# A change to a kernel

A Trainium2 kernel in Tile. Each change is traced through the code before it is run; then its result is given, and at the end why.

## The inputs

From the reference program:

~~~python
D_MODEL = 1024
BATCH = 1
SEQ = 256
DEPTH = 1
ATT_HEADS = 8
HEAD_DIM = 64
ATT_WIDTH = ATT_HEADS * HEAD_DIM
MOBA_BLOCK = 256
MOBA_TOPK = 3
Q_CHUNK = 64
ATT_SCALE = 1.0 / math.sqrt(HEAD_DIM)
SSM_WIDTH = D_MODEL // 2
SSM_GROUP = 16
SSM_GROUPS = SSM_WIDTH // SSM_GROUP
SSM_STATE = 64
DT_MIN = 1e-3
DT_MAX = 1e-1
D_FF = 2816
N_ADA = 9
EPS = 1e-6
NEG = -1e30
IN_SPLITS = [ATT_WIDTH, 2 * ATT_WIDTH, 3 * ATT_WIDTH, 3 * ATT_WIDTH + SSM_WIDTH,
             3 * ATT_WIDTH + SSM_WIDTH + D_MODEL]
IN_COLS = 3 * ATT_WIDTH + SSM_WIDTH + 2 * D_MODEL
kernel_name = "hybrid_moba_s5_macaron_adaln"
_first_inputs = setup_inputs
_narrow_inputs = setup_inputs
~~~

The reference program's inputs, by name, type and shape:

~~~text
x: float32 [1, 256, 1024]
c: float32 [1, 1024]
w_ada: float32 [1, 1024, 9216]
b_ada: float32 [1, 9216]
norm_ffn1: float32 [1, 1024]
w_ffn1_in: float32 [1, 1024, 5632]
w_ffn1_out: float32 [1, 2816, 1024]
norm_mix: float32 [1, 1024]
w_in: float32 [1, 1024, 4096]
lam_re: float32 [1, 32, 64]
lam_im: float32 [1, 32, 64]
log_dt: float32 [1, 32]
ssm_b_re: float32 [1, 32, 64, 16]
ssm_b_im: float32 [1, 32, 64, 16]
ssm_c_re: float32 [1, 32, 16, 64]
ssm_c_im: float32 [1, 32, 16, 64]
ssm_d: float32 [1, 512]
w_glu: float32 [1, 512, 512]
b_glu: float32 [1, 512]
w_br_att: float32 [1, 512, 1024]
w_br_ssm: float32 [1, 512, 1024]
w_out: float32 [1, 1024, 1024]
norm_ffn2: float32 [1, 1024]
w_ffn2_in: float32 [1, 1024, 5632]
w_ffn2_out: float32 [1, 2816, 1024]
norm_final: float32 [1024]
~~~

## The kernel

This version passes the check below.

~~~python
import math
from collections import deque
from contextlib import ExitStack
import concourse.bass as bass
import concourse.tile as tile
from concourse import mybir
from concourse._compat import with_exitstack
from concourse.masks import make_identity
F32 = mybir.dt.float32
F32R = mybir.dt.float32r
I32 = mybir.dt.int32
AF = mybir.ActivationFunctionType
ALU = mybir.AluOpType
S = 256
D = 1024
FF = 2816
KD = D // 128
NPAIR = FF // 256
HEADS = 8
SCALE = 0.125
EPS = 1e-6
MAGIC = 12582912.0
NC4 = S // 4
NRAW = 4
NSPLIT = 4
AHEAD = 3
FILL_DELAY = 4
PUMP = 2
HOLD = 2
KTILES = 7
@with_exitstack
def kernel_body(ctx, tc, T, out, dbg=None):
    nc = tc.nc
    ctx.enter_context(tc.manual_schedule())
    const = ctx.enter_context(tc.tile_pool(name="const", bufs=1))
    pool = ctx.enter_context(tc.tile_pool(name="pool", bufs=1))
    psum = ctx.enter_context(tc.tile_pool(name="psum", bufs=1, space=bass.MemoryType.PSUM))
    def bank(i):
        return psum.tile([128, 512], F32, tag=f"bank{i}", name=f"bank{i}")
    def sb(tag, shape, dt=F32, bufs=1, name=None):
        return pool.tile(shape, dt, tag=tag, name=name or tag, bufs=bufs)
    x, w_ada, w_in = T["x"], T["w_ada"][0], T["w_in"][0]
    NFF = FF // 128
    raw_items = []
    quanta = []
    def add_unit(view, srcs, halves):
        raw_items.append(("w", view, srcs))
        for f in halves:
            quanta.append((len(raw_items) - 1, f))
    def in_unit(w, c0):
        add_unit(
            [KD, 256], [(slice(None), w[:, c0:c0 + 256].rearrange("(k p) c -> p k c", p=128))],
            [lambda r: r[:, :, 0:128], lambda r: r[:, :, 128:256]],
        )
    def two_unit(w, c0, c1):
        add_unit(
            [KD, 256],
            [(slice(128 * i, 128 * i + 128), w[:, c:c + 128].rearrange("(k p) c -> p k c", p=128))
             for i, c in enumerate((c0, c1))],
            [lambda r: r[:, :, 0:128], lambda r: r[:, :, 128:256]],
        )
    def row_unit(w, k0):
        add_unit(
            [2, D], [(slice(None), w[k0 * 128:(k0 + 2) * 128, :].rearrange("(k p) c -> p k c", p=128))],
            [lambda r: r[:, 0:1, :], lambda r: r[:, 1:2, :]],
        )
    def ada_unit(v, j):
        raw_items.append(("a", [2, D], [(
            slice(None),
            w_ada[j * 256:(j + 1) * 256, v * D:(v + 1) * D].rearrange("(k p) c -> p k c", p=128),
        )], v, j))
    def ada_block(b):
        raw_items.append(("b", [KD, 256], [
            (slice(128 * n, 128 * n + 128),
             w_ada[:, v * D + b * 128:v * D + (b + 1) * 128].rearrange("(k p) c -> p k c", p=128))
            for n, v in enumerate((1, 0))
        ]))
    def ffn_plan(first):
        if first:
            pairs = [(j, j + 1) for j in range(first, NFF - 1, 2)] + [(NFF - 1,)]
            outs = [2, 4] + [2] * (len(pairs) - 3) + [4]
        else:
            pairs = [(j, j + 1) for j in range(0, NFF, 2)]
            outs = [0] + [2] * (len(pairs) - 1)
        plan, o = [], 0
        for p, n in zip(pairs, outs):
            plan.append(("in", p))
            for _ in range(n):
                plan.append(("out", o))
                o += 1
        while o < NFF - HOLD:
            plan.append(("out", o))
            o += 1
        return plan
    def ffn_units(w_gu, w_down, first, spread):
        spread = deque(spread)
        units = []
        if first:
            fc = first * 128
            for kb in range(KD):
                ada_block(kb)
                src = w_gu[kb * 128:(kb + 1) * 128, :].rearrange("p (g f) -> p g f", g=2)[:, :, 0:fc]
                add_unit([2, fc], [(slice(None), src)], [lambda r: r[:, 0:1, :], lambda r: r[:, 1:2, :]])
        for kind, a in ffn_plan(first) + [("out", o) for o in range(NFF - HOLD, NFF)]:
            if kind == "in":
                if len(a) == 2:
                    units.append(lambda a=a: in_unit(w_gu, a[0] * 128))
                    units.append(lambda a=a: in_unit(w_gu, FF + a[0] * 128))
                else:
                    units.append(lambda a=a: two_unit(w_gu, a[0] * 128, FF + a[0] * 128))
            elif a % 2 == 0:
                units.append(lambda a=a: row_unit(w_down, a))
        total, put, room = len(spread), 0, len(units) - 5
        for n, u in enumerate(units):
            u()
            while put < total and put * room < total * (n + 1):
                ada_unit(*spread.popleft())
                put += 1
    ffn_units(T["w_ffn1_in"][0], T["w_ffn1_out"][0], KTILES, [(v, j) for v in (2, 4, 3) for j in range(4)])
    for j in range(2):
        add_unit(
            [4, 512], [(slice(None), w_in[j * 512:(j + 1) * 512, 1024:1536].rearrange("(k p) c -> p k c", p=128))],
            [lambda r: r[:, 0:2, :], lambda r: r[:, 2:4, :]],
        )
    mix_ada = deque((v, j) for v in (5, 7, 6) for j in range(4))
    def mix_sprinkle(n=1):
        for _ in range(n):
            if mix_ada:
                ada_unit(*mix_ada.popleft())
    def quarter_units(w, n):
        for j in range(n):
            add_unit(
                [4, 512], [(slice(None), w[:, j * 512:(j + 1) * 512].rearrange("(k p) c -> p k c", p=128))],
                [lambda r: r[:, :, 0:256], lambda r: r[:, :, 256:512]],
            )
    for c0 in (1536, 1792, 0, 256, 512, 768):
        in_unit(w_in, c0)
    for j in range(8):
        in_unit(w_in, 2048 + 256 * j)
        mix_sprinkle()
    quarter_units(T["w_glu"][0], 1)
    quarter_units(T["w_br_att"][0], 2)
    quarter_units(T["w_br_ssm"][0], 2)
    for j in range(4):
        row_unit(T["w_out"][0], 2 * j)
        mix_sprinkle(2 if j < 2 else 0)
    assert not mix_ada
    ffn_units(T["w_ffn2_in"][0], T["w_ffn2_out"][0], 0, [(8, j) for j in range(4)])
    state = {"loaded": 0, "split": 0, "q": 0}
    done = set()
    raw_tiles = {}
    split_tiles = {}
    acc = {}
    pe_fill = deque()
    def load():
        while state["loaded"] < len(raw_items) and (state["loaded"] < NRAW or state["loaded"] - NRAW in done):
            i = state["loaded"]
            a, b = raw_items[i][1]
            r = sb("raw", [128, 2048], bufs=NRAW)[:, 0:a * b].rearrange("p (a b) -> p a b", a=a)
            for cs, src in raw_items[i][2]:
                nc.sync.dma_start(out=r[:, :, cs], in_=src)
            raw_tiles[i] = r
            state["loaded"] += 1
    def consume_ada(i):
        v, j = raw_items[i][3:]
        r = raw_tiles.pop(i)
        if j == 0:
            acc[v] = sb("acc", [128, D], bufs=2)
        a = acc[v]
        for k in range(2):
            cs = csil[:, 2 * j + k, 0:1]
            if j == 0 and k == 0:
                nc.vector.tensor_scalar(a, r[:, k, :], cs, None, op0=ALU.mult)
            else:
                nc.vector.scalar_tensor_tensor(out=a, in0=r[:, k, :], scalar=cs, in1=a, op0=ALU.mult, op1=ALU.add)
        if j == 3:
            ada_done(v)
    def finish(i):
        done.add(i)
        load()
    def run_ada(i):
        while i < len(raw_items) and raw_items[i][0] == "a" and i not in done:
            consume_ada(i)
            finish(i)
            i += 1
    def ensure_split(q):
        while state["split"] <= min(q, len(quanta) - 1):
            k = state["split"]
            i, view = quanta[k]
            if i not in raw_tiles:
                return
            r = view(raw_tiles[i])
            a, b = r.shape[1:]
            hi = sb("w_hi", [128, 1024], F32R, bufs=NSPLIT)[:, 0:a * b].rearrange("p (a b) -> p a b", a=a)
            lo = sb("w_lo", [128, 1024], F32R, bufs=NSPLIT)[:, 0:a * b].rearrange("p (a b) -> p a b", a=a)
            nc.scalar.copy(hi, r)
            nc.vector.tensor_tensor(out=lo, in0=r, in1=hi.bitcast(F32), op=ALU.subtract)
            split_tiles[k] = (hi, lo)
            state["split"] += 1
            if k + 1 == len(quanta) or quanta[k + 1][0] != i:
                raw_tiles.pop(i)
                finish(i)
                run_ada(i + 1)
    def fill(force=False):
        if pe_fill and (force or pe_fill[0][0] <= state["q"]):
            pe_fill.popleft()[1]()
    def nextq(ahead=AHEAD):
        q = state["q"]
        state["q"] += 1
        ensure_split(q + ahead)
        assert q in split_tiles
        return split_tiles.pop(q)
    def mm3(o, st, mv, first, last):
        nc.tensor.matmul(o, st[0], mv[0], start=first, stop=False)
        nc.tensor.matmul(o, st[0], mv[1], start=False, stop=False)
        nc.tensor.matmul(o, st[1], mv[0], start=False, stop=last)
    rows = [const.tile([n, 128], F32, name=f"rows{i}") for i, n in enumerate((8, 80, 56))]
    nc.scalar.dma_start(out=rows[0], in_=T["c"].rearrange("o (k p) -> (o k) p", p=128))
    nc.scalar.dma_start(out=rows[1][0:72, :], in_=T["b_ada"].rearrange("o (k p) -> (o k) p", p=128))
    nc.scalar.dma_start(out=rows[1][72:80, :], in_=T["norm_ffn1"].rearrange("o (k p) -> (o k) p", p=128))
    xn = [sb(f"ssm_G{t}", [128, D]) for t in range(2)]
    for t in range(2):
        nc.sync.dma_start(out=xn[t], in_=x[0, t * 128:(t + 1) * 128, :])
    load()
    def small_loads():
        r0 = 0
        for nm in ("lam_re", "lam_im"):
            nc.gpsimd.dma_start(out=rows[2][r0:r0 + 16, :], in_=T[nm][0].rearrange("(i g) p -> i (g p)", g=2))
            r0 += 16
        for nm, n in (("norm_mix", 8), ("norm_ffn2", 8), ("ssm_d", 4), ("b_glu", 4)):
            nc.gpsimd.dma_start(out=rows[2][r0:r0 + n, :], in_=T[nm].rearrange("o (k p) -> (o k) p", p=128))
            r0 += n
        nc.gpsimd.dma_start(out=ldt2, in_=T["log_dt"].rearrange("o (i g) -> (o g) i", g=2))
    ident = const.tile([128, 128], F32, name="ident")
    make_identity(nc, ident)
    ones = const.tile([128, 128], F32, name="ones")
    nc.vector.memset(ones, 1.0)
    one1 = ones[:, 0:1]
    mhalf = const.tile([128, 2], F32, name="mhalf")
    nc.vector.memset(mhalf, -0.5)
    csil = const.tile([128, KD, 32], F32, name="csil")
    nc.gpsimd.memset(csil, 0.0)
    xT = const.tile([128, KD, S], F32, name="xT")
    ldt2 = const.tile([2, 16], F32, name="ldt2")
    sel = const.tile([2, 2, 64], F32, name="sel")
    cols0 = const.tile([128, 80], F32, name="cols0")
    cols = const.tile([128, 56], F32, name="cols")
    bada = cols0[:, 0:72].rearrange("p (v k) -> p v k", k=KD)
    ldt = const.tile([128, 16], F32, name="ldt")
    norm_cols = {1: cols0[:, 72:80], 4: cols[:, 32:40], 7: cols[:, 40:48]}
    hbglu = const.tile([128, 4], F32, name="hbglu")
    dq = const.tile([128, 16], F32, name="dq")
    lam_r, lam_i = cols[:, 0:16], cols[:, 16:32]
    def small_inputs():
        p = bank(7)
        nc.tensor.transpose(p[:, 0:56], rows[2], ident[0:56, 0:56])
        nc.tensor.matmul(p[:, 64:80], sel.rearrange("k a b -> k (a b)"), ldt2, start=True, stop=True)
        nc.vector.tensor_copy(cols, p[:, 0:56])
        nc.vector.tensor_copy(ldt, p[:, 64:80])
        nc.vector.tensor_scalar(hbglu, cols[:, 52:56], 0.5, None, op0=ALU.mult)
        dv = dq.rearrange("p (j n) -> p j n", n=4)
        for n in range(4):
            nc.scalar.copy(dv[96:128, :, n], cols[32 * n:32 * n + 32, 48:52])
    ada = {v: const.tile([128, KD], F32, name=f"ada{v}") for v in range(9)}
    def ada_cols(v, p, ks):
        o, b = ada[v][:, ks], bada[:, v, ks]
        if v in norm_cols:
            nc.vector.scalar_tensor_tensor(out=o, in0=p, scalar=1.0, in1=b, op0=ALU.add, op1=ALU.add)
            nc.vector.tensor_tensor(out=o, in0=o, in1=norm_cols[v][:, ks], op=ALU.mult)
        else:
            nc.vector.tensor_tensor(out=o, in0=p, in1=b, op=ALU.add)
            if v % 3 == 2:
                nc.vector.tensor_scalar(o, o, 0.5, None, op0=ALU.mult)
    def ada_done(v):
        a = acc.pop(v)
        def do_cols():
            p = bank(3)
            for k in range(KD):
                nc.tensor.matmul(p[:, k:k + 1], a[:, k * 128:(k + 1) * 128], one1, start=True, stop=True)
            ada_cols(v, p[:, 0:KD], slice(0, KD))
        pe_fill.append((state["q"] + FILL_DELAY, do_cols))
    block_sb = {}
    def ada_block_mm(b):
        i = 2 * b
        r = raw_tiles.pop(i)
        p = bank(7)
        for k in range(KD):
            q = 32 * (k % 4)
            nc.tensor.matmul(
                p[q:q + 32, 0:256], csil[:, k, :], r[:, k, :], start=(k < 4), stop=(k >= 4), tile_position=(0, q)
            )
        finish(i)
        a = sb("acc", [128, 256], bufs=2)
        nc.scalar.copy(a, p[:, 0:256])
        block_sb[b] = a
    def ada_block_cols(b):
        a = block_sb.pop(b)
        p = bank(7)
        for n in range(2):
            nc.tensor.matmul(p[:, n:n + 1], a[:, n * 128:(n + 1) * 128], one1, start=True, stop=True)
        ks = slice(b, b + 1)
        ada_cols(1, p[:, 0:1], ks)
        ada_cols(0, p[:, 1:2], ks)
    def rstd_of(srcs):
        r = sb("rstd", [128, 4], bufs=2)
        for t in range(2):
            nc.vector.tensor_scalar(r[:, t:t + 1], srcs[t], 1.0 / D, EPS, op0=ALU.mult, op1=ALU.add)
        nc.gpsimd.tensor_tensor(out=r[:, 2:4], in0=r[:, 0:2], in1=mhalf, op=ALU.pow)
        return r[:, 2:4]
    def rstd_rows(r, p):
        for t in range(2):
            dg = sb("diag", [128, 128], bufs=2)
            nc.vector.tensor_scalar(dg, ident, r[:, t:t + 1], None, op0=ALU.mult)
            nc.tensor.matmul(p[:, t * 128:(t + 1) * 128], ones, dg, start=True, stop=True)
        return p[:, 0:S]
    def new_h():
        return sb("h_hi", [128, KD, S], F32R), sb("h_lo", [128, KD, S], F32R)
    def make_h(h, l, rb, ks):
        A, B = ada[3 * l + 1], ada[3 * l]
        pend = []
        def low():
            k, t = pend.pop(0)
            nc.vector.scalar_tensor_tensor(
                out=h[1][:, k, :], in0=t, scalar=B[:, k:k + 1], in1=h[0][:, k, :].bitcast(F32),
                op0=ALU.add, op1=ALU.subtract,
            )
        for k in ks:
            t = sb("h_t", [128, S], bufs=3)
            nc.vector.scalar_tensor_tensor(
                out=t, in0=xT[:, k, :], scalar=A[:, k:k + 1], in1=rb, op0=ALU.mult, op1=ALU.mult
            )
            nc.scalar.activation(h[0][:, k, :], t, AF.Identity, bias=B[:, k:k + 1])
            pend.append((k, t))
            if len(pend) > 1:
                low()
        while pend:
            low()
    def hk(h, k):
        return h[0][:, k, :], h[1][:, k, :]
    def tile_b(o, w, h, nk, c0=0):
        hi, lo = w
        for k in range(nk):
            mm3(o, (hi[:, k, c0:c0 + 128], lo[:, k, c0:c0 + 128]), hk(h, k), k == 0, k == nk - 1)
    def out_banks():
        bs = [bank(4 + j) for j in range(4)]
        return [bs[j // 2][:, (j % 2) * S:(j % 2) * S + S] for j in range(KD)]
    def proj_mm(ob, w, a, j, first, last):
        mm3_o = ob[j]
        wj = (w[0][:, 0, j * 128:(j + 1) * 128], w[1][:, 0, j * 128:(j + 1) * 128])
        nc.tensor.matmul(mm3_o, wj[0], a[0], start=first and j % 2 == 0, stop=False)
        nc.tensor.matmul(mm3_o, wj[0], a[1], start=False, stop=False)
        nc.tensor.matmul(mm3_o, wj[1], a[0], start=False, stop=last and j % 2 == 1)
    def proj_tail(ob, ws, acts, gate, first, each=None):
        sums = [bank(2), bank(3)]
        todo = deque()
        def col():
            j, sq = todo.popleft()
            for t in range(2):
                nc.tensor.matmul(
                    sums[t][:, 0:1], sq[:, t * 128:(t + 1) * 128], one1, start=(j == 0), stop=(j == KD - 1)
                )
            if each:
                each(j)
        for g in range(KD // 2):
            js = (2 * g, 2 * g + 1)
            for n in range(HOLD):
                for j in js:
                    proj_mm(ob, ws[n], acts[n], j, first and n == 0, n == HOLD - 1)
            while todo:
                col()
            for j in js:
                nc.vector.scalar_tensor_tensor(
                    out=xT[:, j, :], in0=ob[j], scalar=gate[:, j:j + 1], in1=xT[:, j, :], op0=ALU.mult, op1=ALU.add
                )
                sq = sb("h_t", [128, S], bufs=3)
                nc.scalar.activation(sq, xT[:, j, :], AF.Square)
                todo.append((j, sq))
            if g % 2 == 1:
                ensure_split(state["q"] + AHEAD - HOLD)
        while todo:
            col()
        return rstd_of([s[:, 0:1] for s in sums])
    def act_tile(g):
        return sb(f"a{g % 5}", [128, 2, 2, S], F32R)
    def ffn_evac(dst, pg, pu, n):
        s = sb("silu", [128, 2, S], bufs=1)[:, 0:n, :]
        nc.scalar.activation(s, pg, AF.Silu)
        f = sb("act_f", [128, 2, S], bufs=1)[:, 0:n, :]
        nc.vector.tensor_tensor(out=f, in0=s, in1=pu, op=ALU.mult)
        nc.scalar.copy(dst[:, :, 0, :], f)
        nc.vector.tensor_tensor(out=dst[:, :, 1, :], in0=f, in1=dst[:, :, 0, :].bitcast(F32), op=ALU.subtract)
    def ffn(h, gate, first, step, prepare=None, each=None):
        acts = {}
        ng = 0
        if first:
            for i in range(14):
                prepare(0, i)
            pb = [bank(b) for b in range(first)]
            for kb in range(KD):
                w = [nextq(1), nextq(0)]
                for n in range(2):
                    for b in range(first):
                        if kb + 1 < KD:
                            prepare(kb + 1, n * first + b)
                        elif n * first + b in (3, 7):
                            ensure_split(state["split"])
                        o = pb[b][:, n * S:(n + 1) * S]
                        hi, lo = (z[:, 0, b * 128:(b + 1) * 128] for z in w[n])
                        nc.tensor.matmul(o, hi, h[0][:, kb, :], start=(kb == 0 and n == 0), stop=False)
                        nc.tensor.matmul(o, hi, h[1][:, kb, :], start=False, stop=False)
                        nc.tensor.matmul(o, lo, h[0][:, kb, :], start=False, stop=(kb == KD - 1 and n == 1))
            for b in range(first):
                if b % 2 == 0:
                    at = act_tile(ng)
                    ng += 1
                d = at[:, b % 2:b % 2 + 1]
                p3 = pb[b].rearrange("p (a b) -> p a b", a=2)
                ffn_evac(d, p3[:, 0:1, :], p3[:, 1:2, :], 1)
                acts[b] = (d[:, 0, 0, :], d[:, 0, 1, :])
        ob = None
        start = not first
        for kind, a in ffn_plan(first):
            if kind == "in":
                pg, pu = bank(0), bank(1)
                for p in (pg, pu):
                    if start:
                        w = [nextq() for _ in a]
                        for k in range(KD):
                            for n in range(2):
                                hi, lo = w[n]
                                o = p[:, n * S:(n + 1) * S]
                                hs, ls = hk(h, k)
                                nc.tensor.matmul(o, hi[:, k, :], hs, start=(k == 0 and n == 0), stop=False)
                                nc.tensor.matmul(o, hi[:, k, :], ls, start=False, stop=False)
                                nc.tensor.matmul(o, lo[:, k, :], hs, start=False, stop=(k == KD - 1 and n == 1))
                        start = False
                        continue
                    for n in range(len(a)):
                        tile_b(p[:, n * S:(n + 1) * S], nextq(), h, KD)
                        step()
                at = act_tile(ng)
                ng += 1
                n = len(a)
                g3, u3 = (p.rearrange("p (a b) -> p a b", a=2)[:, 0:n, :] for p in (pg, pu))
                ffn_evac(at[:, 0:n], g3, u3, n)
                for i, j in enumerate(a):
                    acts[j] = (at[:, i, 0, :], at[:, i, 1, :])
            else:
                if ob is None:
                    ob = out_banks()
                w = nextq()
                for j in range(KD):
                    proj_mm(ob, w, acts[a], j, a == 0, False)
                step()
        ws = [nextq(ahead=NSPLIT - 1 - i) for i in range(HOLD)]
        return proj_tail(ob, ws, [acts[NFF - HOLD + i] for i in range(HOLD)], gate, False, each)
    P16 = [128, 16]
    ssm = {}
    prep_ok = [True]
    def small(name, shape=P16):
        return const.tile(list(shape), F32, name=name)
    scr_n = iter(range(1000))
    def tt(o, a, b, op):
        nc.vector.tensor_tensor(out=o, in0=a, in1=b, op=op)
    def stt(o, a, s, b, op0, op1):
        nc.vector.scalar_tensor_tensor(out=o, in0=a, scalar=s, in1=b, op0=op0, op1=op1)
    def ts1(o, a, s0, op0, s1=None, op1=None):
        if op1 is None:
            nc.vector.tensor_scalar(o, a, s0, None, op0=op0)
        else:
            nc.vector.tensor_scalar(o, a, s0, s1, op0=op0, op1=op1)
    def scratch(n):
        return [const.tile(P16, F32, name=f"scr{next(scr_n)}") for _ in range(n)]
    def exp_exact(o, a):
        t, k, r, p = scratch(4)
        ts1(r, a, 88.0, ALU.min, -87.0, ALU.max)
        yield
        ts1(t, r, 1.0 / math.log(2.0), ALU.mult, MAGIC, ALU.add)
        yield
        ts1(k, t, -MAGIC, ALU.add)
        yield
        stt(r, k, -0.693359375, r, ALU.mult, ALU.add)
        yield
        stt(r, k, 2.12194440e-4, r, ALU.mult, ALU.add)
        yield
        ts1(p, r, 1.0 / 5040, ALU.mult)
        yield
        for n in (720, 120, 24, 6, 2, 1):
            stt(p, p, 1.0 / n, r, ALU.add, ALU.mult)
            yield
        ts1(t, k, MAGIC + 127.0, ALU.add)
        yield
        nc.vector.tensor_scalar(t.bitcast(I32), t.bitcast(I32), 23, None, op0=ALU.logical_shift_left)
        yield
        stt(o, p, 1.0, t, ALU.add, ALU.mult)
        yield
    PI_A = 3.140625
    PI_B = 0.0009670257568359375
    PI_C = 6.277114152908325e-07
    def sincos(si, co, a):
        t, k, r, p, p2 = scratch(5)
        ts1(t, a, 1.0 / math.pi, ALU.mult, MAGIC, ALU.add)
        yield
        ts1(k, t, -MAGIC, ALU.add)
        yield
        stt(r, k, -PI_A, a, ALU.mult, ALU.add)
        ts1(t, k, 0.5, ALU.mult, MAGIC, ALU.add)
        yield
        stt(r, k, -PI_B, r, ALU.mult, ALU.add)
        ts1(t, t, -MAGIC, ALU.add)
        yield
        stt(r, k, -PI_C, r, ALU.mult, ALU.add)
        stt(k, t, -2.0, k, ALU.mult, ALU.add)
        yield
        tt(t, r, r, ALU.mult)
        tt(k, k, k, ALU.mult)
        yield
        ts1(p, t, 1.0 / math.factorial(13), ALU.mult)
        ts1(p2, t, -1.0 / math.factorial(14), ALU.mult)
        ts1(k, k, -2.0, ALU.mult, 1.0, ALU.add)
        yield
        for n in (12, 10, 8, 6, 4, 2):
            if n > 2:
                stt(p, p, (-1.0) ** ((n - 1) // 2) / math.factorial(n - 1), t, ALU.add, ALU.mult)
            stt(p2, p2, (-1.0) ** (n // 2) / math.factorial(n), t, ALU.add, ALU.mult)
            yield
        stt(p, p, 1.0, r, ALU.add, ALU.mult)
        stt(co, p2, 1.0, k, ALU.add, ALU.mult)
        yield
        tt(si, p, k, ALU.mult)
        yield
    def together(*gens):
        gens = list(gens)
        while gens:
            for g in list(gens):
                if next(g, gens) is gens:
                    gens.remove(g)
                else:
                    yield
    def cmul(o_r, o_i, a_r, a_i, b_r, b_i, tmp):
        tt(o_r, a_r, b_r, ALU.mult)
        tt(tmp, a_i, b_i, ALU.mult)
        yield
        tt(o_i, a_r, b_i, ALU.mult)
        tt(o_r, o_r, tmp, ALU.subtract)
        yield
        tt(tmp, a_i, b_r, ALU.mult)
        tt(o_i, o_i, tmp, ALU.add)
        yield
    def csq(o_r, o_i, a_r, a_i):
        t, = scratch(1)
        tt(t, a_i, a_i, ALU.mult)
        stt(o_i, a_r, 2.0, a_i, ALU.mult, ALU.mult)
        tt(o_r, a_r, a_r, ALU.mult)
        tt(o_r, o_r, t, ALU.subtract)
    b_buf = sb("kT", [128, 3, 16, 16])
    b_raw, ptmp = [b_buf[:, 0], b_buf[:, 1]], b_buf[:, 2]
    pc_buf = sb("qT", [128, 4, 16, 16])
    pcs = [[pc_buf[:, 2 * i], pc_buf[:, 2 * i + 1]] for i in range(2)]
    c_raw = [sb(n, [128, 4, 2, 64]) for n in ("ssm_Pr", "ssm_Pi")]
    def ssm_loads():
        for i, nm in enumerate(("ssm_b_re", "ssm_b_im")):
            nc.sync.dma_start(out=b_raw[i], in_=T[nm][0].rearrange("(i g) p c -> (g p) i c", g=2))
        for i, nm in enumerate(("ssm_c_re", "ssm_c_im")):
            nc.sync.dma_start(out=c_raw[i][:, :, 0, :], in_=T[nm][0].rearrange("(j g) c p -> (g c) j p", g=8))
            nc.gpsimd.tensor_copy(c_raw[i][:, :, 1, :], c_raw[i][:, :, 0, :])
    def bc(a, n):
        return a.unsqueeze(2).to_broadcast([128, 16, n])
    def ssm_prep():
        dt, mag, ang, si, co = (small(n) for n in ("dt", "mag", "ang", "si", "co"))
        a_r, a_i, f_r, f_i = (small(n) for n in ("a_r", "a_i", "f_r", "f_i"))
        small_inputs()
        ssm_loads()
        yield
        yield from exp_exact(dt, ldt)
        tt(mag, lam_r, dt, ALU.mult)
        tt(ang, lam_i, dt, ALU.mult)
        yield
        yield from together(exp_exact(mag, mag), sincos(si, co, ang))
        t, k, r, p = scratch(4)
        tt(a_r, mag, co, ALU.mult)
        tt(t, lam_r, lam_r, ALU.mult)
        tt(a_i, mag, si, ALU.mult)
        tt(k, lam_i, lam_i, ALU.mult)
        ts1(r, a_r, -1.0, ALU.add)
        yield
        tt(t, t, k, ALU.add)
        tt(f_r, r, lam_r, ALU.mult)
        tt(p, a_i, lam_i, ALU.mult)
        nc.vector.reciprocal(t, t)
        yield
        tt(f_i, a_i, lam_r, ALU.mult)
        tt(k, r, lam_i, ALU.mult)
        tt(f_r, f_r, p, ALU.add)
        yield
        tt(mag, mag, mag, ALU.mult)
        tt(f_i, f_i, k, ALU.subtract)
        tt(f_r, f_r, t, ALU.mult)
        yield
        tt(mag, mag, mag, ALU.mult)
        tt(f_i, f_i, t, ALU.mult)
        R = sb("ssm_R", [128, 16, NC4])
        yield
        yield
        nc.scalar.copy(R, bc(mag, NC4))
        nc.gpsimd.memset(R[:, :, 0:1], 0.0)
        ssm["R"] = R
        yield
        Gp = [sb(f"big{i}", [128, 16, 4, 2, 16]) for i in range(2)]
        for g in Gp:
            nc.gpsimd.memset(g, 0.0)
        pw = pcs
        def place(dst, tau, srcs):
            for d, s in zip(dst, srcs):
                for g in range(2):
                    nc.scalar.copy(d[64 * g:64 * g + 64, :, tau, g, :], s[64 * g:64 * g + 64])
        cur = pw[0]
        yield from cmul(cur[0], cur[1], b_raw[0], b_raw[1], bc(f_r, 16), bc(f_i, 16), ptmp)
        for n in range(1, 4):
            nxt = pw[n % 2]
            yield from cmul(nxt[0], nxt[1], cur[0], cur[1], bc(a_r, 16), bc(a_i, 16), ptmp)
            place(Gp, 4 - n, cur)
            cur = nxt
            yield
        yield
        place(Gp, 0, cur)
        prep_ok[0] = False
        yield
        yield
        Cm = [sb(f"v{i}", [128, 16, 2, 16]) for i in range(2)]
        Cc = pcs[1]
        for m in Cm:
            nc.gpsimd.memset(m, 0.0)
        for i in range(2):
            p = bank(3)
            for j in range(4):
                nc.tensor.transpose(
                    p[:, j * 128:(j + 1) * 128], c_raw[i][:, j].rearrange("p a b -> p (a b)"), ident
                )
            pv = p.rearrange("p (i g c) -> p i g c", g=2, c=16)
            for g in range(2):
                rs = slice(64 * g, 64 * g + 64)
                for d in (Cc[i][rs], Cm[i][rs, :, g, :]):
                    nc.scalar.activation(d, pv[rs, :, g, :], AF.Copy, scale=-1.0 if i else 1.0)
            yield
        G = [sb(f"ssm_G{i}", [128, 16, 128]) for i in range(2)]
        for i in range(2):
            for q in range(4):
                p = bank(2 + q % 2)
                for n in range(4):
                    nc.tensor.transpose(
                        p[:, n * 128:(n + 1) * 128],
                        Gp[i][:, 4 * q + n].rearrange("p t g c -> p (t g c)"), ident,
                    )
                nc.scalar.copy(
                    G[i][:, 4 * q:4 * q + 4, :].rearrange("p a b -> p (a b)"), p
                )
                yield
        ssm["G"] = G
        p = bank(3)
        for i in range(16):
            for n in range(2):
                nc.tensor.matmul(
                    p[:, i * 32:(i + 1) * 32],
                    Gp[n][:, i].rearrange("p t g c -> p (t g c)"),
                    Cm[n][:, i].rearrange("p g c -> p (g c)"),
                    start=(n == 0), stop=(n == 1),
                )
        L = sb("ssm_L", [128, 16, 4, 32])
        nc.gpsimd.memset(L, 0.0)
        pq = p.rearrange("p (i c) -> p i c", c=32)
        k0 = sb("ssm_U", [128, 16, 32])
        hi = slice(96, 128)
        tt(k0[hi], ident[hi, 96:128].unsqueeze(1).to_broadcast([32, 16, 32]),
           dq[hi].unsqueeze(2).to_broadcast([32, 16, 32]), ALU.mult)
        tt(k0[hi], k0[hi], pq[hi], ALU.add)
        for t0 in range(4):
            rs = slice(32 * t0, 32 * t0 + 32)
            for t1 in range(t0, 4):
                s = 3 - (t1 - t0)
                src = k0[hi] if s == 3 else pq[32 * s:32 * s + 32]
                nc.scalar.copy(L[rs, :, t1, :], src)
        ssm["L"] = L
        yield
        H = [sb(f"big{i}", [128, 16, 4, 2, 16]) for i in range(2)]
        for h in H:
            nc.gpsimd.memset(h, 0.0)
            yield
        yield
        cur = Cc
        for n in range(4):
            nxt = pcs[n % 2]
            ar, ai = bc(a_r, 16), bc(a_i, 16)
            tt(nxt[0], cur[0], ar, ALU.mult)
            tt(ptmp, cur[1], ai, ALU.mult)
            yield
            tt(nxt[1], cur[1], ar, ALU.mult)
            tt(nxt[0], nxt[0], ptmp, ALU.add)
            yield
            tt(ptmp, cur[0], ai, ALU.mult)
            tt(nxt[1], nxt[1], ptmp, ALU.subtract)
            yield
            yield
            place(H, n, nxt)
            cur = nxt
            yield
        ssm["H"] = H
        E = [(si, co)]
        e_r, e_i = co, si
        for n in range(2):
            n_r, n_i = small(f"e{n}r"), small(f"e{n}i")
            csq(n_r, n_i, e_r, e_i)
            e_r, e_i = n_r, n_i
        Pr = sb("ssm_Pr", [128, 16, NC4])
        Pi = sb("ssm_Pi", [128, 16, NC4])
        tm = Cm[0].rearrange("p i g c -> p i (g c)")
        nc.gpsimd.memset(Pr[:, :, 0:1], 1.0)
        nc.gpsimd.memset(Pi[:, :, 0:1], 0.0)
        yield
        k = 1
        while k < NC4:
            yield from cmul(Pr[:, :, k:2 * k], Pi[:, :, k:2 * k], Pr[:, :, 0:k], Pi[:, :, 0:k],
                 bc(e_r, k), bc(e_i, k), tm[:, :, 0:k])
            k *= 2
            if k < NC4:
                n_r, n_i = small(f"e{k}kr"), small(f"e{k}ki")
                csq(n_r, n_i, e_r, e_i)
                e_r, e_i = n_r, n_i
            yield
        ssm["P"] = (Pr, Pi)
    dist = const.tile([128, S], F32, name="dist")
    def attn_consts():
        di = sb("dist_i", [128, S], I32)
        nc.gpsimd.iota(di, pattern=[[-1, S]], base=128, channel_multiplier=1)
        nc.vector.tensor_copy(dist, di)
        nc.gpsimd.affine_select(
            out=dist, in_=dist, compare_op=ALU.is_ge, fill=1.0e32, base=128,
            pattern=[[-1, S]], channel_multiplier=1,
        )
    colp = bank(7)
    nc.tensor.transpose(colp[:, 0:8], rows[0], ident[0:8, 0:8])
    nc.scalar.activation(csil[:, :, 0:1], colp[:, 0:8].unsqueeze(2), AF.Silu)
    small_loads()
    nc.gpsimd.memset(sel, 1.0)
    nc.gpsimd.affine_select(
        out=sel, in_=sel, compare_op=ALU.is_equal, fill=0.0, base=0, pattern=[[-1, 2], [0, 64]], channel_multiplier=1
    )
    ss = const.tile([128, 2], F32, name="ss0")
    for t in range(2):
        nc.scalar.activation(sb(f"big{t}", [128, D]), xn[t], AF.Square, accum_out=ss[:, t:t + 1])
    r0 = rstd_of([ss[:, t:t + 1] for t in range(2)])
    for j in range(4):
        p = bank(j)
        for n in range(2):
            for t in range(2):
                k = 2 * j + n
                nc.tensor.transpose(
                    p[:, n * S + t * 128:n * S + (t + 1) * 128], xn[t][:, k * 128:(k + 1) * 128], ident
                )
        dst = xT[:, 2 * j:2 * j + 2, :].rearrange("p a b -> p (a b)")
        if j % 2:
            nc.scalar.copy(dst, p)
        else:
            nc.vector.tensor_copy(dst, p)
    colp = bank(7)
    nc.tensor.transpose(colp[:, 0:80], rows[1], ident[0:80, 0:80])
    nc.vector.tensor_copy(cols0, colp[:, 0:80])
    rb0 = sb("at_bias", [128, S])
    nc.vector.tensor_copy(rb0, rstd_rows(r0, bank(4)))
    prep = ssm_prep()
    h = new_h()
    def step1():
        fill()
        pump(PUMP)
    def pump(n, early=False):
        for _ in range(n):
            if prep_ok[0] or not early:
                next(prep, None)
    def prepare(kb, i):
        if i == 2:
            ada_block_mm(kb)
        if i == 5:
            ada_block_cols(kb)
            make_h(h, 0, rb0, (kb,))
        if i == 7:
            ensure_split(2 * kb)
        if i == 9:
            ensure_split(2 * kb + 1)
        if i > 2 and kb > 1:
            pump(2, True)
    r = ffn(h, ada[2], KTILES, step1, prepare)
    for _ in prep:
        pass
    attn_consts()
    while pe_fill:
        fill(True)
    rb = rstd_rows(r, bank(2))
    h = new_h()
    make_h(h, 1, rb, range(KD))
    vb = [bank(0), bank(1)]
    vt = [sb(f"v{t}", [128, 512]) for t in range(2)]
    for q in range(4):
        w = nextq()
        for kk in range(2):
            k = 2 * q + kk
            for t in range(2):
                ts = slice(t * 128, (t + 1) * 128)
                mm3(vb[t], (h[0][:, k, ts], h[1][:, k, ts]), (w[0][:, kk, :], w[1][:, kk, :]), k == 0, k == KD - 1)
    for t in range(2):
        nc.scalar.copy(vt[t], vb[t])
    U = sb("ssm_U", [128, 16, NC4 + 1])
    nc.gpsimd.memset(U[:, :, 0:1], 0.0)
    for j in range(4):
        p = bank(4 + j)[:, 0:S]
        tile_b(p, nextq(), h, KD)
        fill()
        pv = p.rearrange("p (c t) -> p t c", t=4)
        for n in range(4):
            for t in range(4):
                o = U[32 * t:32 * t + 32, 4 * j + n, 1:NC4 + 1]
                i_ = pv[32 * n:32 * n + 32, t, :]
                if t < 2:
                    nc.scalar.copy(o, i_)
                else:
                    nc.vector.tensor_copy(o, i_)
    qT = sb("qT", [128, 4, S])
    kT = sb("kT", [128, 4, S])
    S_b = {}
    def s_mm(f):
        S_b[f] = (bank(2), bank(3))
        for i in range(8):
            for n in range(2):
                nc.tensor.matmul(
                    S_b[f][n][:, i * 64:(i + 1) * 64], ssm["G"][n][:, 8 * f + i, :],
                    U[:, 8 * f + i, 0:NC4], start=True, stop=True,
                )
    Xs = {}
    scan_b = []
    def scan(f):
        Pr, Pi = (t[:, 8 * f:8 * f + 8, :] for t in ssm["P"])
        Rf = ssm["R"][:, 8 * f:8 * f + 8, :].rearrange("p a b -> p (a b)")
        sr, si = (b.rearrange("p (a b) -> p a b", a=8) for b in S_b[f])
        shp = [128, 8, NC4]
        ac = sb(f"a{f}", [128, 2] + shp[1:])
        a, c = ac[:, 0], ac[:, 1]
        if f == 0:
            scan_b.append(sb("a3", [128, 2] + shp[1:]))
        b = scan_b[0][:, f]
        flat = lambda z: z.rearrange("p a b -> p (a b)")
        tt(a, Pr, sr, ALU.mult)
        tt(b, Pi, si, ALU.mult)
        tt(a, a, b, ALU.add)
        tt(c, Pr, si, ALU.mult)
        tt(b, Pi, sr, ALU.mult)
        tt(c, c, b, ALU.subtract)
        yield
        z = sb("a2", [128, 2] + shp[1:])
        zr, zi = z[:, 0], z[:, 1]
        nc.vector.tensor_tensor_scan(out=flat(zr), data0=Rf, data1=flat(a), initial=0.0, op0=ALU.mult, op1=ALU.add)
        nc.vector.tensor_tensor_scan(out=flat(zi), data0=Rf, data1=flat(c), initial=0.0, op0=ALU.mult, op1=ALU.add)
        xr, xi = a, c
        tt(xr, Pr, zr, ALU.mult)
        yield
        tt(b, Pi, zi, ALU.mult)
        tt(xr, xr, b, ALU.subtract)
        tt(xi, Pr, zi, ALU.mult)
        tt(b, Pi, zr, ALU.mult)
        tt(xi, xi, b, ALU.add)
        Xs[f] = (xr, xi)
        yield
    Y_b = {}
    def y_mm(f):
        Y_b[f] = bank(2 + f)
        for i in range(8):
            o = Y_b[f][:, i * 64:(i + 1) * 64]
            ii = 8 * f + i
            for n in range(2):
                nc.tensor.matmul(
                    o, ssm["H"][n][:, ii].rearrange("p t g c -> p (t g c)"), Xs[f][n][:, i, :],
                    start=(n == 0), stop=False,
                )
            nc.tensor.matmul(
                o, ssm["L"][:, ii].rearrange("p t c -> p (t c)"), U[:, ii, 1:NC4 + 1], start=False, stop=True
            )
    yg = {}
    def gelu(f):
        if f == 0:
            yt = sb("a2", [128, 4, S])
            yg.update({j: yt[:, j, :] for j in range(4)})
        for j in range(2):
            ov = yg[2 * f + j].rearrange("p (c t) -> p t c", t=4)
            for n in range(4):
                i = 4 * j + n
                for t in range(4):
                    nc.scalar.activation(
                        ov[32 * n:32 * n + 32, t, :], Y_b[f][32 * t:32 * t + 32, i * 64:(i + 1) * 64],
                        AF.Gelu_apprx_tanh,
                    )
    at_s = []
    sc_b = {}
    pn = {}
    ya = []
    pv_b = {}
    def qk_mm(hd):
        j, o = hd // 2, 64 * (hd % 2)
        p = bank(0)
        sc_b[hd] = p
        nc.tensor.matmul(p[:, 0:128], qT[o:o + 64, j, 0:128], kT[o:o + 64, j, 0:128], start=True, stop=True)
        nc.tensor.matmul(p[:, 128:384], qT[o:o + 64, j, 128:256], kT[o:o + 64, j, :], start=True, stop=True)
    def softmax(hd):
        p = sc_b.pop(hd)
        bt = sb("at_bias", [128, S])
        nc.scalar.mul(bt, dist, -(2.0 ** -(hd + 1)) / SCALE)
        if not at_s:
            at_s.append(sb("a4", [128, 2, 512]))
        s = at_s[0][:, hd % 2, 0:384]
        st = sb("at_st", [128, 8], bufs=2)
        e = sb("at_e", [128, 384], bufs=2)
        regs = [(slice(0, 128), slice(128, 256)), (slice(128, 384), slice(0, 256))]
        for n, (r, b) in enumerate(regs):
            nc.vector.tensor_tensor_reduce(
                out=s[:, r], in0=bt[:, b], in1=p[:, r], scale=1.0, scalar=-3.0e38,
                op0=ALU.add, op1=ALU.max, accum_out=st[:, n:n + 1],
            )
        nc.vector.tensor_scalar(st[:, 2:4], st[:, 0:2], -SCALE, None, op0=ALU.mult)
        for n, (r, b) in enumerate(regs):
            nc.scalar.activation(
                e[:, r], s[:, r], AF.Exp, bias=st[:, 2 + n:3 + n], scale=SCALE, accum_out=st[:, 4 + n:5 + n]
            )
        nc.vector.reciprocal(st[:, 6:8], st[:, 4:6])
        for n, (r, b) in enumerate(regs):
            nc.vector.tensor_scalar(e[:, r], e[:, r], st[:, 6 + n:7 + n], None, op0=ALU.mult)
        pn[hd] = e
    pts = {}
    def p_t(hd):
        e = pn.pop(hd)
        p = bank(1)
        for n in range(3):
            nc.tensor.transpose(p[:, n * 128:(n + 1) * 128], e[:, n * 128:(n + 1) * 128], ident)
        t = sb(("silu", "act_f")[hd % 2], [128, 384])
        nc.scalar.copy(t[:, 0:256], p[:, 0:256])
        nc.scalar.copy(t[:, 256:384], p[:, 256:384])
        pts[hd] = t
    def pv_mm(hd):
        j, o = hd // 2, 64 * (hd % 2)
        if hd % 2 == 0:
            pv_b[j] = bank(7)
        p = pv_b[j]
        t = pts.pop(hd)
        if not ya:
            ya.extend(sb(n, [128, 4, S], F32R) for n in ("ssm_Pr", "ssm_Pi"))
        cs = slice(hd * 64, hd * 64 + 64)
        nc.tensor.matmul(p[o:o + 64, 0:256], vt[0][:, cs], t[:, 0:256], start=True, stop=False)
        nc.tensor.matmul(p[o:o + 64, 128:256], vt[1][:, cs], t[:, 256:384], start=False, stop=True)
        if hd % 2 == 1:
            pp = pv_b.pop(j)[:, 0:S]
            nc.scalar.copy(ya[0][:, j, :], pp)
            nc.vector.tensor_tensor(out=ya[1][:, j, :], in0=pp, in1=ya[0][:, j, :].bitcast(F32), op=ALU.subtract)
    for j in range(4):
        p = bank(4 + j)[:, 0:S]
        tile_b(p, nextq(), h, KD)
        nc.scalar.copy(qT[:, j, :], p)
        if j == 1:
            s_mm(0)
    sg = [scan(0), scan(1)]
    for j in range(4):
        p = bank(4 + j)[:, 0:S]
        tile_b(p, nextq(), h, KD)
        nc.scalar.copy(kT[:, j, :], p)
        if j < 3:
            next(sg[0], None)
        if j == 1:
            s_mm(1)
    gt = [sb(f"ssm_G{i}", [128, KD, S]) for i in range(2)]
    events = {}
    def at(n, f, *a):
        events.setdefault(n, []).append((f, a))
    for hd in range(8):
        at(hd, qk_mm, hd)
        at(hd, softmax, hd)
        at(hd + 2, p_t, hd)
        at(hd + 3, pv_mm, hd)
    at(0, lambda: next(sg[1], None))
    at(1, lambda: next(sg[1], None))
    at(2, lambda: next(sg[1], None))
    at(2, y_mm, 0)
    at(5, y_mm, 1)
    at(12, gelu, 0)
    at(13, gelu, 1)
    for n in range(16):
        g, j = divmod(n, 8)
        p = bank(4 + n % 3)[:, 0:S]
        tile_b(p, nextq(), h, KD)
        nc.scalar.activation(gt[g][:, j, :], p, AF.Tanh, scale=0.5)
        for f, a in events.get(n, []):
            f(*a)
        if n >= 14:
            fill()
    yy = (sb("h_hi", [128, KD, S], F32R), sb("h_lo", [128, KD, S], F32R))
    yh = [y[:, 0:4, :] for y in yy]
    ys = [y[:, 4:8, :] for y in yy]
    for j in range(4):
        nc.scalar.copy(yh[0][:, j, :], yg[j])
        nc.vector.tensor_tensor(out=yh[1][:, j, :], in0=yg[j], in1=yh[0][:, j, :].bitcast(F32), op=ALU.subtract)
    def glu():
        for q in range(2):
            p = bank(2 + q)
            w = nextq()
            tgs = sb(f"a{q}", [128, 2, S])
            for c in range(2):
                tile_b(p[:, c * S:(c + 1) * S], w, yh, 4, c * 128)
            for c in range(2):
                j = 2 * q + c
                pp = p[:, c * S:(c + 1) * S]
                tg = tgs[:, c, :]
                nc.scalar.activation(tg, pp, AF.Tanh, bias=hbglu[:, j:j + 1], scale=0.5)
                stt(tg, tg, 1.0, yg[j], ALU.add, ALU.mult)
                nc.scalar.activation(ys[0][:, j, :], tg, AF.Copy, scale=0.5)
                stt(ys[1][:, j, :], tg, 0.5, ys[0][:, j, :].bitcast(F32), ALU.mult, ALU.subtract)
    glu()
    m1 = sb("big0", [128, KD, S])
    for q in range(4):
        p = bank(4 + q)
        w = nextq()
        for c in range(2):
            tile_b(p[:, c * S:(c + 1) * S], w, ya, 4, c * 128)
        fill()
        p3 = p.rearrange("p (a b) -> p a b", a=2)
        stt(m1[:, 2 * q:2 * q + 2, :], gt[0][:, 2 * q:2 * q + 2, :], 1.0, p3, ALU.add, ALU.mult)
    mg = (sb("big1", [128, KD, S], F32R), sb("ssm_L", [128, KD, S], F32R))
    for q in range(4):
        p = bank(4 + q)
        w = nextq()
        for c in range(2):
            tile_b(p[:, c * S:(c + 1) * S], w, ys, 4, c * 128)
        fill()
        p3 = p.rearrange("p (a b) -> p a b", a=2)
        js = slice(2 * q, 2 * q + 2)
        mt = sb(f"a{3 + q % 2}", [128, 2, S])
        stt(mt, gt[1][:, js, :], 1.0, p3, ALU.add, ALU.mult)
        tt(m1[:, js, :], m1[:, js, :], mt, ALU.add)
        nc.scalar.copy(mg[0][:, js, :], m1[:, js, :])
        tt(mg[1][:, js, :], m1[:, js, :], mg[0][:, js, :].bitcast(F32), ALU.subtract)
    ob = out_banks()
    for k in range(KD - HOLD):
        w = nextq()
        for j in range(KD):
            proj_mm(ob, w, (mg[0][:, k, :], mg[1][:, k, :]), j, k == 0, False)
        fill()
    while pe_fill:
        fill(True)
    ws = [nextq(ahead=NSPLIT - 1 - i) for i in range(HOLD)]
    ks = range(KD - HOLD, KD)
    r = proj_tail(ob, ws, [(mg[0][:, k, :], mg[1][:, k, :]) for k in ks], ada[5], False)
    while pe_fill:
        fill(True)
    rb = rstd_rows(r, bank(2))
    h = new_h()
    make_h(h, 2, rb, range(KD))
    nf = sb("big0", [128, D])
    nc.gpsimd.dma_start(out=nf, in_=T["norm_final"].unsqueeze(0).to_broadcast([128, D]))
    fb = {}
    def each(j):
        if j == 0:
            for t in range(2):
                for c in range(2):
                    fb[t, c] = bank((0, 1, 4, 5)[2 * t + c])
        for t in range(2):
            nc.tensor.transpose(
                fb[t, j // 4][:, (j % 4) * 128:(j % 4 + 1) * 128], xT[:, j, t * 128:(t + 1) * 128], ident
            )
    r = ffn(h, ada[8], 0, fill, each=each)
    for t in range(2):
        o = sb(("ssm_Pr", "ssm_Pi")[t], [128, D])
        for c in range(2):
            cs = slice(c * 512, (c + 1) * 512)
            stt(o[:, cs], fb[t, c], r[:, t:t + 1], nf[:, cs], ALU.mult, ALU.mult)
            nc.sync.dma_start(out=out[0, t * 128:(t + 1) * 128, cs], in_=o[:, cs])
_INS = ["x", "c", "w_ada", "b_ada", "norm_ffn1", "w_ffn1_in", "w_ffn1_out", "norm_mix", "w_in",
        "lam_re", "lam_im", "log_dt", "ssm_b_re", "ssm_b_im", "ssm_c_re", "ssm_c_im", "ssm_d",
        "w_glu", "b_glu", "w_br_att", "w_br_ssm", "w_out", "norm_ffn2", "w_ffn2_in", "w_ffn2_out",
        "norm_final"]
_OUTS = [((1, 256, 1024), "float32")]
def kernel(**inputs):
    import numpy as _np
    import concourse.bacc as _bacc
    import concourse.tile as _tile
    from concourse import mybir as _mybir
    from concourse.bass_utils import run_bass_kernel_spmd as _run
    nc = _bacc.Bacc("TRN2", target_bir_lowering=False, num_devices=1)
    arrays, args = {}, {}
    for name in _INS:
        a = _np.ascontiguousarray(inputs[name])
        arrays[f"in_{name}_dram"] = a
        args[name] = nc.dram_tensor(f"in_{name}_dram", a.shape, _mybir.dt.from_np(a.dtype), kind="ExternalInput").ap()
    outs = []
    for i, (shape, dtype) in enumerate(_OUTS):
        dt = _mybir.dt.from_np(_np.dtype(dtype))
        outs.append(nc.dram_tensor(f"out_{i}_dram", shape, dt, kind="ExternalOutput").ap())
    with _tile.TileContext(nc) as tc:
        kernel_body(tc, args, outs[0])
    r = _run(nc, [arrays], core_ids=[0])
    return r.results[0]["out_0_dram"]
~~~

## The check

Each version is built for the chip and then run in the instruction-level simulator with its race detector on. The run must end, and the outputs must be finite and agree with the reference within bounds. A version can fail by a data race, a semaphore race, a deadlock, NaN or inf, wrong values, a read of memory that it has not written, or a refusal by the build. The simulator fills memory that was never written with NaN and refuses most reads of bytes that still belong to an earlier tile. Tile gives a tile its slot at its first write; tiles of one tag take their slots in the order in which the code first writes them, while other ready work may be reordered; a deadlock over slots is found when the kernel is built. The race detector takes semaphore waits and drains, with what follows from them, as order. Queue order serves between TensorE's matmuls and transposes, except in the row-tile case below; on another engine it does not order a compute instruction's write after an earlier compute instruction's read, whatever the distance. It also counts as data races, when nothing orders them, two engines on one PSUM bank and 32-partition quadrant, reads included; two matmuls from different row tiles of one tiling mode into one bank and quadrant; and two Pool instructions in which different Q7 cores both read or both write the same 16 partitions, the cores being counted from each operand's start partition. A wait on an engine's compute instruction covers its earlier compute instructions. Most reads of SBUF or PSUM bytes last written under another tensor's name are refused, padding included.

## Change 1, to the kernel above

~~~diff
--- before.py
+++ after.py
@@ -26,6 +26,7 @@
 AHEAD = 3
 FILL_DELAY = 4
 PUMP = 2
+MIX_ADA = (0, 0, 1, 1, 1, 1, 1, 1, 1, 1, 1, 1, 1, 1)
 HOLD = 2
 KTILES = 7
 @with_exitstack
@@ -133,17 +134,17 @@
                 [4, 512], [(slice(None), w[:, j * 512:(j + 1) * 512].rearrange("(k p) c -> p k c", p=128))],
                 [lambda r: r[:, :, 0:256], lambda r: r[:, :, 256:512]],
             )
-    for c0 in (1536, 1792, 0, 256, 512, 768):
+    for n, c0 in enumerate((1536, 1792, 0, 256, 512, 768)):
         in_unit(w_in, c0)
+        mix_sprinkle(MIX_ADA[n])
     for j in range(8):
         in_unit(w_in, 2048 + 256 * j)
-        mix_sprinkle()
+        mix_sprinkle(MIX_ADA[6 + j])
     quarter_units(T["w_glu"][0], 1)
     quarter_units(T["w_br_att"][0], 2)
     quarter_units(T["w_br_ssm"][0], 2)
     for j in range(4):
         row_unit(T["w_out"][0], 2 * j)
-        mix_sprinkle(2 if j < 2 else 0)
     assert not mix_ada
     ffn_units(T["w_ffn2_in"][0], T["w_ffn2_out"][0], 0, [(8, j) for j in range(4)])
     state = {"loaded": 0, "split": 0, "q": 0}
@@ -566,6 +567,7 @@
             nc.gpsimd.tensor_copy(c_raw[i][:, :, 1, :], c_raw[i][:, :, 0, :])
     def bc(a, n):
         return a.unsqueeze(2).to_broadcast([128, 16, n])
+    Gp = [sb(f"big{i}", [128, 16, 4, 2, 16]) for i in range(2)]
     def ssm_prep():
         dt, mag, ang, si, co = (small(n) for n in ("dt", "mag", "ang", "si", "co"))
         a_r, a_i, f_r, f_i = (small(n) for n in ("a_r", "a_i", "f_r", "f_i"))
@@ -606,9 +608,6 @@
         nc.gpsimd.memset(R[:, :, 0:1], 0.0)
         ssm["R"] = R
         yield
-        Gp = [sb(f"big{i}", [128, 16, 4, 2, 16]) for i in range(2)]
-        for g in Gp:
-            nc.gpsimd.memset(g, 0.0)
         pw = pcs
         def place(dst, tau, srcs):
             for d, s in zip(dst, srcs):
@@ -658,14 +657,23 @@
                 yield
         ssm["G"] = G
         p = bank(3)
-        for i in range(16):
+        for j in range(4):
             for n in range(2):
-                nc.tensor.matmul(
-                    p[:, i * 32:(i + 1) * 32],
-                    Gp[n][:, i].rearrange("p t g c -> p (t g c)"),
-                    Cm[n][:, i].rearrange("p g c -> p (g c)"),
-                    start=(n == 0), stop=(n == 1),
-                )
+                for q in range(4):
+                    nc.tensor.matmul(
+                        p[32 * q:32 * q + 32, j * 128:(j + 1) * 128],
+                        Cm[n][:, 4 * j + q].rearrange("p g c -> p (g c)"),
+                        Gp[n][:, 4 * j + q].rearrange("p t g c -> p (t g c)"),
+                        start=(n == 0), stop=(n == 1), tile_position=(0, 32 * q),
+                    )
+        kt = b_buf.rearrange("p a b c -> p (a b c)")[:, 0:512]
+        nc.scalar.copy(kt, p)
+        yield
+        yield
+        p = bank(2)
+        for j in range(4):
+            nc.tensor.transpose(p[:, j * 128:(j + 1) * 128], kt[:, j * 128:(j + 1) * 128], ident)
+        yield
         L = sb("ssm_L", [128, 16, 4, 32])
         nc.gpsimd.memset(L, 0.0)
         pq = p.rearrange("p (i c) -> p i c", c=32)
@@ -747,7 +755,7 @@
     )
     ss = const.tile([128, 2], F32, name="ss0")
     for t in range(2):
-        nc.scalar.activation(sb(f"big{t}", [128, D]), xn[t], AF.Square, accum_out=ss[:, t:t + 1])
+        nc.scalar.activation(sb("ssm_L", [128, D]), xn[t], AF.Square, accum_out=ss[:, t:t + 1])
     r0 = rstd_of([ss[:, t:t + 1] for t in range(2)])
     for j in range(4):
         p = bank(j)
@@ -767,6 +775,8 @@
     nc.vector.tensor_copy(cols0, colp[:, 0:80])
     rb0 = sb("at_bias", [128, S])
     nc.vector.tensor_copy(rb0, rstd_rows(r0, bank(4)))
+    for g in Gp:
+        nc.gpsimd.memset(g, 0.0)
     prep = ssm_prep()
     h = new_h()
     def step1():
@@ -787,7 +797,7 @@
         if i == 9:
             ensure_split(2 * kb + 1)
         if i > 2 and kb > 1:
-            pump(2, True)
+            pump(1, True)
     r = ffn(h, ada[2], KTILES, step1, prepare)
     for _ in prep:
         pass
@@ -976,17 +986,18 @@
     def at(n, f, *a):
         events.setdefault(n, []).append((f, a))
     for hd in range(8):
-        at(hd, qk_mm, hd)
-        at(hd, softmax, hd)
-        at(hd + 2, p_t, hd)
-        at(hd + 3, pv_mm, hd)
+        n = 2 * hd - (hd > 6)
+        at(n, qk_mm, hd)
+        at(n, softmax, hd)
+        at(n + 1, p_t, hd)
+        at(n + 2, pv_mm, hd)
     at(0, lambda: next(sg[1], None))
     at(1, lambda: next(sg[1], None))
     at(2, lambda: next(sg[1], None))
     at(2, y_mm, 0)
     at(5, y_mm, 1)
-    at(12, gelu, 0)
-    at(13, gelu, 1)
+    at(8, gelu, 0)
+    at(9, gelu, 1)
     for n in range(16):
         g, j = divmod(n, 8)
         p = bank(4 + n % 3)[:, 0:S]
@@ -994,7 +1005,7 @@
         nc.scalar.activation(gt[g][:, j, :], p, AF.Tanh, scale=0.5)
         for f, a in events.get(n, []):
             f(*a)
-        if n >= 14:
+        if n >= 11:
             fill()
     yy = (sb("h_hi", [128, KD, S], F32R), sb("h_lo", [128, KD, S], F32R))
     yh = [y[:, 0:4, :] for y in yy]
~~~

### Trace

1. Hunks, in order.
 - `MIX_ADA`: new 14-entry tuple.
 - The units of `w_in` now call `mix_sprinkle(MIX_ADA[n])` and `mix_sprinkle(MIX_ADA[6 + j])`; the calls beside `w_out` go. This reorders `raw_items`, and so the writes of tag `acc` (two slots).
 - `Gp` (tags `big0`, `big1`) is named earlier and its memsets move ahead of `ssm_prep()`.
 - The K block: matmuls with swapped operands and column tiles in bank 3, a copy to `kt` in `b_buf`, transposes into bank 2.
 - The Square junk output goes to tag `ssm_L`.
 - Early pump count falls from 2 to 1.
 - Attention events are respaced, `gelu` moves to n=8 and 9, and the gate loop's `fill()` starts at n=11.

2. The tuple. It has two zeros and twelve ones, so 12 items leave `mix_ada`, which held 3 × 4. `assert not mix_ada` holds. Placement: (5,0) to (5,3) follow c0 = 0, 256, 512, 768; (7,0) to (7,3) follow gate units j=0..3; (6,0) to (6,3) follow j=4..7.

3. Quanta of the mix part, counted from its first. v takes 0..3, the U units 4..7, q 8..11, k 12..15, the gates 16..31 (gate n uses 16+n), glu 32 and 33. An ada item is consumed when the unit in front of it has its last quantum split, through `run_ada(i + 1)`. `nextq` splits up to q+3.
 - (5,0) follows quantum 9, so it is consumed in `nextq` of 6.
 - (5,3) follows quantum 15: `nextq` of 12, the first k tile. `ada_done(5)` then pushes `do_cols` with threshold 13+4 = 17.
 - (7,0) follows 17: `nextq` of 14. The second `acc` slot is taken here.
 - (7,3) follows 23: `nextq` of 20, gate n=4; its threshold is 25.
 - (6,0) follows 25: `nextq` of 22, gate n=6.

4. Is the slot of `acc[5]` free when `acc[6]` is first written at gate n=6? `acc[v] = sb("acc", [128, D], bufs=2)` gives the third tile after 5 and 7. The last reader of `acc[5]` is `do_cols`: `nc.tensor.matmul(p[:, k:k + 1], a[:, k * 128:(k + 1) * 128], one1, ...)`, emitted only by `fill()`. The U loop calls `fill()` with state q at 5..8, before anything is pushed at 12. The q loop and the k loop call none; `s_mm`, `scan`, `softmax`, `p_t`, `pv_mm`, `y_mm` and `gelu` call none. The gate loop has `if n >= 11: fill()`. So the reader of `acc[5]` is emitted at n=11, five gates after the first write of `acc[6]`. The reader of `acc[7]` comes later still, at n=12.

5. Follow the wait. The write of `acc[6]` is a Vector instruction (`nc.vector.tensor_scalar(a, r[:, k, :], cs, ...)`) and needs the slot of `acc[5]` or `acc[7]`. Neither is released until TensorE runs its `do_cols`. On TensorE those stand behind gates 7 to 10. Gate 10 needs quantum 26, whose low half is `nc.vector.tensor_tensor(out=lo, ...)`, emitted on Vector after the stuck write (quantum 26 is split in the `nextq` of 23). The kernel enters `tc.manual_schedule()`, which by its name keeps the written order. Vector queues are strict FIFO, as the Trainium skill's PSUM page states, so the cycle closes: Vector waits for TensorE, TensorE for Vector.

6. Could the old code have had the same inversion? There (5,3) followed quantum 23, threshold 25, filled at n=14, and (6,0) followed the first `w_out` row unit, quantum 43, consumed in `nextq` of 40. By then `fill()` at n=14 and those of the `m1` loop had emitted the reader of 5. The old order always put the reader first; only the new sprinkle breaks it. Moving the fill from 14 to 11 is too late by five gates.

7. Could freer reordering rescue it? `do_cols` of 5 depends only on `acc[5]` and bank 3, whose earlier user `y_mm(1)` is released by `gelu(1)` at n=9. A scheduler free to hoist it could proceed, but the printed lines do not show how far `manual_schedule` lets it. This is the one doubt.

8. `Gp` and the junk. `sb("ssm_L", [128, D])` twice on a one-slot tag: each is written and then dropped, so the second waits for a finished first. `L` and later `mg[1]` follow in order. `Gp`'s first write is the Pool memset, which covers the whole tile before `place` writes parts of it. `H` reuses `big0` and `big1` after the transposes and the K matmuls have read `Gp`. No stale read here.

9. K block. Stationary `Cm[n][:, 4 * j + q]` is [128, 32], moving `Gp` is [128, 128], output partitions 32q..32q+31 with `tile_position=(0, 32 * q)`: it matches the output start. These are column tiles of one row position on disjoint quadrants, which the PSUM page allows in one bank. In quadrant q, j=0 is started and finished (n=0, n=1) before j=1's `start` clears that quadrant's bits, so no open group loses a sum. `kt` is floats 0..511 of `b_buf`, the two `b_raw` parts, dead by now; `ptmp` is 512..767, untouched. The transpose gives [tgc, j·128 + 32q + gc], that is column 32·(4j+q): the layout `pq` expects.

10. Pump of 1. Calls with i>2 for kb 2..7 number 11 × 6 = 66, against about 71 yields up to `prep_ok[0] = False`, so a few go to `step1`. About 50 steps of two pumps cover the remaining 70 or so yields, and `for _ in prep` drains any rest. Bank 2 across its `yield` meets no FFN bank user then, since pairs use 0, 1 and outputs 4..7.

11. Events. Head 7 is at n=13, `p_t` 14, `pv_mm` 15, inside range(16). `ya` is first written by head 1's `pv_mm` at n=4; the scan's last `Pr` read is at n=2. `gelu(0)` at 8 and `gelu(1)` at 9 follow `y_mm` at 2 and 5, and tag `a2` has its `z` done by n=2. All in order.

12. Weighing. The one fault is the third `acc` tile, first written at gate 6 while the readers of both earlier tiles are emitted from gate 11. In written order it is certain and is met at build. The forecast is a slot deadlock; the remaining chance lies in step 7's reordering.

Verdict before the run: it deadlocks (chance of passing: 8 in 100).

### Result

The version deadlocked.

~~~text
DeadlockException: Deadlock detected!
Tile acc_3970 (needed by I-3971, InstTensorScalarPtr from kernel.py::174) is waiting for a slot of tag 'acc' (without tag= or offset=, a tile's tag is its name) of pool 'pool' (bufs=2); all of that tag's slots are held by acc_3211, acc_3556.
Tile raw_3973 (needed by I-3974, InstDMACopy from kernel.py::162) is waiting for a slot of tag 'raw' (without tag= or offset=, a tile's tag is its name) of pool 'pool' (bufs=4); all of that tag's slots are held by raw_3732, raw_3851, raw_3855, raw_3968.
If the tiles on a line above must be live at the same time, raise bufs= for their tag or give some of them another tag.
  line 1111, in kernel: with _tile.TileContext(nc) as tc:
~~~

## Trying a fix

Steps 4 and 5 found it: `acc_3970` is the tile of `acc[6]`, and `acc_3211`, `acc_3556` are those of 5 and 7. The raw line follows from the stalled Vector queue. One repair is to emit the `do_cols` of 5 between its threshold 17 and gate n=6, while bank 3 is free.

~~~diff
--- before.py
+++ after.py
@@ -1006,5 +1006,5 @@
         for f, a in events.get(n, []):
             f(*a)
-        if n >= 11:
+        if n == 3 or n >= 11:
             fill()
     yy = (sb("h_hi", [128, KD, S], F32R), sb("h_lo", [128, KD, S], F32R))
~~~

At n=3 state q is 20, past threshold 17, so 5 gives up its slot before 6 is written. Bank 3 was last read by `scan(1)` at n=0 and is next written by `y_mm(1)` at n=5. The reader of 7 comes at n=11, after `gelu(1)`; that of 6, threshold 33, comes in the `m1` loop, after `glu`. The risk left is a fault hidden by the build failure, in the pump count, the K block or the early `Gp`; steps 8 to 11 speak against it. Chance of passing: 87 in 100.

The patched version passed the check.

The run confirms that a reader of v=5 emitted at n=3, ahead of the v=6 write, lets the build finish, and the outputs agree; the patched version was not run on a chip. The patch cures the fault. It keeps every hunk of the change. The v=5 reader moves from n=11 to n=3 and now takes bank 3 before `y_mm(1)`; the v=7 reader moves with it, from n=12 to n=11. No hunk is proven alone, the pump count and the K block included.

## Why change 1 failed

The rule: when a tag's slots are all held, the last use of one of the held tiles must be able to run without the write that waits for the slot and without anything held up behind that write. A reader written before the write, on work that does not need it, meets this. Here both readers were written after it, on TensorE behind gates that need later Vector work. It comes from the message (all slots held) and the code (emission order). The original kernel wrote `acc[6]` only in `nextq` of 40, when the fills from n=14 had already emitted the v=5 reader.

On a chip. The build stops while the instructions are being ordered, so no program exists and nothing reaches a chip.

The trace in hindsight. The forecast was right. Step 4 decided it: third `acc` tile at gate 6, first reader emitted at gate 11.

One statement stops short, in step 5: "On TensorE those stand behind gates 7 to 10". The loop runs `tile_b` before `fill()`, so the v=5 reader stands behind gate 11 too, and the v=7 reader behind gate 12; the cycle is unchanged.

The counts in steps 2, 3, 6, 10 and 11 recompute: 12 items, quantum 25 in `nextq` of 22, quantum 43 in `nextq` of 40, 66 early pumps against 71 yields, head 7 at 13.

Step 5 guessed `manual_schedule` "by its name", and step 7 left hoisting open. The message settles that nothing rescued the build. The failing build stopped before the K block, `Gp` and the events could be checked; the patched version keeps all three and passed.

To carry over. When work that allocates from a tag with few slots is moved earlier in a manually scheduled kernel, find where the deferred last reader of each held tile is emitted, and check that one such reader comes before the write that needs the next slot, or at least depends on nothing that is held up behind that write.
